# A change to a kernel

A Trainium2 kernel in raw Bass. Each change is traced through the code before it is run; then its result is given, and at the end why.

## The inputs

From the reference program:

~~~python
D_MODEL = 1024
BATCH = 1
SEQ = 256
DEPTH = 2
N_A_LAYERS = DEPTH // 2
N_B_LAYERS = DEPTH - N_A_LAYERS
N_DENSE = (DEPTH + 1) // 2
N_MOE = DEPTH // 2
D_RNN = D_MODEL
RNN_BLOCKS = 8
RNN_BLOCK_W = D_RNN // RNN_BLOCKS
CONV_W = 4
LRU_C = 8.0
HEAD_DIM = 64
N_Q_HEADS = D_MODEL // HEAD_DIM
N_KV_HEADS = 4
GROUP = N_Q_HEADS // N_KV_HEADS
WINDOW = 128
BLOCK = 128
ROPE_THETA = 10000.0
D_FF = 3 * D_MODEL
N_EXPERTS = 8
TOP_K = 2
D_FF_EXPERT = 7 * D_MODEL // 2
EPS = 1e-6
F32 = jnp.float32
kernel_name = "hybrid_rglru_yoco_swa_sink_moe"
~~~

The reference program's inputs, by name, type and shape:

~~~text
x: float32 [1, 256, 1024]
c: float32 [1, 1024]
positions: int32 [1, 256]
ada_w: float32 [2, 1024, 6144]
ada_b: float32 [2, 6144]
mix_norm: float32 [2, 1024]
ffn_norm: float32 [2, 1024]
a_w_in: float32 [1, 1024, 2048]
a_conv_w: float32 [1, 4, 1024]
a_conv_b: float32 [1, 1024]
a_gx_w: float32 [1, 8, 128, 128]
a_gx_b: float32 [1, 1024]
a_ga_w: float32 [1, 8, 128, 128]
a_ga_b: float32 [1, 1024]
a_lambda: float32 [1, 1024]
a_w_out: float32 [1, 1024, 1024]
kv_norm: float32 [1024]
kv_ada_w: float32 [1024, 2048]
kv_ada_b: float32 [2048]
w_kv: float32 [1024, 512]
k_norm: float32 [64]
b_w_q: float32 [1, 1024, 1024]
b_q_norm: float32 [1, 64]
b_sinks: float32 [1, 16]
b_w_o: float32 [1, 1024, 1024]
f_w_gu: float32 [1, 1024, 6144]
f_w_down: float32 [1, 3072, 1024]
m_router: float32 [1, 1024, 8]
m_w_gu: float32 [1, 8, 1024, 7168]
m_w_down: float32 [1, 8, 3584, 1024]
~~~

## The kernel

This version passes the check below. Parts that the changes do not touch are left out, as marked.

~~~python
import math
from contextlib import ExitStack
import concourse.bass as bass
from concourse import mybir
F32 = mybir.dt.float32
I32 = mybir.dt.int32
F32R = mybir.dt.float32r
ALU = mybir.AluOpType
ACT = mybir.ActivationFunctionType
AX = mybir.AxisListType
P = 128
D = 1024
SEQ = 256
KC = D // P
# ... lines 15 to 18 left out
HD = 64
NH = D // HD
NKV = 4
EPS = 1e-6
LRU_C = 8.0
CAP = 128
NBLK = -(-SEQ // CAP)
RING = 7
WB = 4
SLOT = 4096
UC = 512
PAIRS_DENSE = D_FF // (2 * P)
# ... lines 31 to 35 left out
class Signal:
    def __init__(self, sem):
        self.sem, self.n = sem, 0
    def up(self, ins):
        ins.then_inc(self.sem, 1)
        self.n += 1
def build(nc, x, c, positions, inv_freq, ada_w, ada_b, mix_norm, ffn_norm, a_w_in, a_conv_w, a_conv_b,
# ... lines 43 to 45 left out
    with ctx:
        def sb(name, shape, dt=F32):
            return ctx.enter_context(nc.sbuf_tensor(name, shape, dt))
        def sem(name):
            return ctx.enter_context(nc.semaphore(name))
        ring = [sb(f"ring{i}", [P, SLOT]) for i in range(RING)]
        xT = sb("xT", [P, KC, SEQ])
        A = sb("A", [P, KC, SEQ])
        cols = sb("cols", [P, 224])
        mod = sb("mod", [P, 112])
        aff = sb("aff", [P, 40])
        gate1 = sb("gate1", [P, 32])
        cact = sb("cact", [P, 8])
# ... lines 59 to 64 stand in the diff
        before = sb("before", [P, P])
        mask = sb("mask", [P, 3 * P])
        iota = sb("iota", [P, NBLK * CAP])
        rms = sb("rms", [P, SEQ])
        rstd = sb("rstd", [P, SEQ])
# ... lines 70 to 97 left out
        bank = [ctx.enter_context(nc.psum_tensor(f"bank{i}", [P, 512], F32)) for i in range(8)]
        with ExitStack() as region:
            def shared(name, shape, dt=F32):
                return region.enter_context(nc.sbuf_tensor(name, shape, dt))
            H = shared("H", [P, KC, SEQ])
            G = shared("G", [P, KC, SEQ])
            B = shared("B", [P, KC, SEQ])
            C = shared("C", [P, KC, SEQ])
            Dd = shared("Dd", [P, KC, SEQ])
            dup = shared("dup", [P, 1024])
            PT = shared("PT", [P, 2, 512])
            rtmp = shared("rtmp", [P, UC])
            kT = shared("kT", [P, NKV, SEQ])
            vt = shared("vt", [P, NB, NKV * HD])
# ... lines 112 to 123 stand in the diff
            xh = shared("xh", [P, 2, KC, CAP], F32R)
            xl = shared("xl", [P, 2, KC, CAP], F32R)
            hs = shared("hs", [P, UC])
            hh = shared("hh", [P, 4, CAP], F32R)
# ... lines 128 to 130 left out
        ada_acc = lambda v: (sqb if v % 4 < 2 else qw)[:, v % 2, :]
# ... lines 132 to 145 left out
        gates, pos, msk = rt[:, 9, :, 0:E], rt[:, 10, :, 0:E], rt[:, 11, :, 0:E]
        CA_BIAS, CA_MIX = 0, 112
        CB = P
        CB_FFN, CB_KVN, CB_CONVW, CB_CONVB, CB_GXB, CB_GAB, CB_LAM, CB_C = (
# ... lines 150 to 154 left out
        ring_full = [sem(f"ring_full{i}") for i in range(RING)]
        consts = sem("consts")
# ... lines 157 to 162 stand in the diff
        ada_mm = sem("ada_mm")
        ada_done = sem("ada_done")
        cact_ready = sem("cact_ready")
# ... lines 166 to 168 left out
        x_new = sem("x_new")
        sq_done = sem("sq_done")
        stat_mm = sem("stat_mm")
        rms_done = sem("rms_done")
        xn_done = sem("xn_done")
        h_done = sem("h_done")
        conv_done = sem("conv_done")
        lam_a = sem("lam_a")
        lam_d = sem("lam_d")
        lru_a = sem("lru_a")
        lru_var = sem("lru_var")
        lru_beta = sem("lru_beta")
        mix_done = sem("mix_done")
        fx_ready = sem("fx_ready")
        fh_ready = sem("fh_ready")
        fl_ready = sem("fl_ready")
        dhi_ready = sem("dhi_ready")
        dlo_ready = sem("dlo_ready")
        dense_used = sem("dense_used")
# ... lines 188 to 256 left out
        def cols_of(w, c0):
            src = w.rearrange("(k p) n -> p k n", p=P)[:, :, c0:c0 + UC]
            return [(lambda s: s[:, 0:KC * UC].rearrange("p (k n) -> p k n", k=KC), src)]
# ... lines 260 to 269 left out
        def unit(name, parts, used_by):
            name_of[name] = len(units)
            units.append(parts)
# ... lines 273 to 283 stand in the diff
                for t in range(GROUPS):
                    for kind in ("g", "u"):
# ... lines 286 to 300 left out
        dense_steps = list(step_order(PAIRS_DENSE))
# ... lines 302 to 308 left out
        def dense_pair_time(n):
            return next((dense_steps[m][0] for m in range(n + 1, DSTEPS) if dense_steps[m][1] == 0), PAIRS_DENSE)
        def ada_beside(t):
            n = ADA_IN_DENSE
# ... lines 313 to 333 stand in the diff
            if t % 2:
# ... lines 335 to 348 stand in the diff
            s = (u - U0) % RING
            sofar[s] += 16 * len(units[u])
            full_at.append((s, sofar[s]))
# ... lines 352 to 354 left out
        for u in range(U0, len(units)):
            s = (u - U0) % RING
            sofar[s] += 16 * len(units[u])
            full_at.append((s, sofar[s]))
# ... lines 359 to 374 stand in the diff
            reg = eng.alloc_register(f"job_{eng.engine.name}")
            eng.reg_mov(reg, E)
            most = eng.value_load(cnt_i[0:1, E:E + 1], min_val=0, max_val=SEQ)
            with eng.If(most > CAP):
                with eng.Fori(0, E) as e:
                    n = eng.value_load(cnt_i[0:1, bass.ds(e, 1)], min_val=0, max_val=SEQ)
                    for b in range(1, NBLK):
                        with eng.If(n > b * CAP):
                            j = eng.snap(reg, min_val=E, max_val=E * NBLK)
                            job(j, e, b, **how)
                            eng.reg_add(reg, reg, 1)
        def dense_raw(t, part):
            row = part if part < 4 else 2 * (t % 2) + part - 4
            s = full_at[name_of[("gu", t) if part < 4 else ("down", t // 2)]][0]
# ... lines 389 to 394 stand in the diff
                (pa_rows, 112, mix_norm.rearrange("l n -> (l n)")), (pb_rows, 0, ffn_norm.rearrange("l n -> (l n)")),
                (pb_rows, 16, kv_norm), (pb_rows, 24, a_conv_w[0].rearrange("l n -> (l n)")),
# ... lines 397 to 401 left out
        def _(sp):
# ... lines 403 to 406 left out
            for u, parts in enumerate(units):
# ... lines 408 to 410 left out
                for dst, src in parts:
                    sp.dma_start(dst(ring[s]), src).then_inc(ring_full[s], 16)
            sp.wait_ge(y_added, 16 * E)
            def job(j, e, blk=0):
                gu = m_w_gu[0][bass.ds(e, 1)].rearrange("o r n -> (o r) n")
                down = m_w_down[0][bass.ds(e, 1)].rearrange("o r n -> (o r) n")
                for i, (kind, t) in enumerate(job_units):
                    sp.wait_ge(lo_ready, j * STEPS + (4 * (i - RING) + 4))
                    for dst, src in moe_part(gu, down, kind, t):
                        sp.dma_start(dst(ring[i % RING]), src).then_inc(ring_full[i % RING], 16)
# ... lines 421 to 430 left out
        def _(pool):
# ... lines 432 to 448 left out
            do(nc.gpsimd.iota(iota_i[:, :], pattern=[[1, NBLK * CAP]], base=0, channel_multiplier=0))
            do(nc.gpsimd.tensor_copy(iota[:, :], iota_i[:, :]))
# ... lines 451 to 456 stand in the diff
                    nc.gpsimd.tensor_scalar(pick(n, e), iota[:, 0:CAP], rank[:, 0, n, e:e + 1], None,
# ... lines 458 to 466 left out
            def scatter(e):
# ... lines 468 to 472 left out
                nc.gpsimd.indirect_dma_start(
                    out=out[0], out_offset=bass.IndirectOffsetOnAxis(ap=lst_i[:, e:e + 1], axis=0),
                    in_=y[:, :], in_offset=None, compute_op=ALU.add).then_inc(y_added, 16)
# ... lines 476 to 485 left out
        def _(act):
            step = Signal(act_step)
            def then(ins, signal=None):
                s = signal or step
                s.up(ins)
                act.wait_ge(s.sem, s.n)
# ... lines 492 to 496 left out
            act.dma_start(inv_bc[:, :], inv_freq.to_broadcast([P, HD // 2])).then_inc(misc_in, 16)
            act.dma_start(kg[:, :], k_norm[None, :].to_broadcast([P, HD])).then_inc(misc_in, 16)
            act.dma_start(qg[:, :], b_q_norm.to_broadcast([P, HD])).then_inc(misc_in, 16)
            act.dma_start(sinks[:, :], b_sinks.to_broadcast([P, NH])).then_inc(misc_in, 16)
            act.dma_start(rt_w[:, :, :], m_router[0].rearrange("(k p) e -> p k e", p=P)).then_inc(misc_in, 16)
            act.wait_ge(consts, CONSTS)
# ... lines 503 to 514 stand in the diff
                        act.wait_ge(xn_done, 4 * q + k // 2 + 1)
                        then(nc.scalar.activation(dst[:, k, :], A[:, k, :], ACT.Identity, scale=aff[:, a0 + k:a0 + k + 1],
                                                  bias=mod[:, sh0 + k:sh0 + k + 1]), h_sig)
            norm(0, [(H, 0, 0)])
            la = Signal(lam_a)
            then(nc.scalar.activation(lru[:, 0, :], cols[:, CB_LAM:CB_LAM + 8], ACT.Abs), la)
# ... lines 521 to 566 stand in the diff
                    after(act, gl_ready, m)
                    for i in range(2):
                        nc.scalar.activation(silu[:, i, :], bank[i][:, 0:SEQ], ACT.Silu).then_inc(silu_done, 1)
                if (part == 1 and t) or (m == PAIRS_DENSE - 1 and part == 4):
                    act.wait_ge(hid_done, m + 1)
                    nc.scalar.activation(gh[:, m % 2, :, :], silu[:, :, :], ACT.Copy).then_inc(gh_ready, 1)
# ... lines 573 to 576 left out
            then(nc.scalar.activation(cos2[:, :, 0:32], turn[:, :, :], ACT.Sin, scale=-1.0, bias=half_pi[:, 0:1]), ra)
            norm(2, [(H, 16, 48), (C, 24, 64)])
# ... lines 579 to 585 stand in the diff
                if T >= 2:
                    act.wait_ge(ss_done, T - 1)
                then(nc.scalar.activation(sqb[:, T % 2, 0:w], bank[a % 2][:, 0:w], ACT.Square), qs)
            def roots(T):
                nh = 4 if T < 2 else 8
                act.wait_ge(ss_done, T + 1)
                then(nc.scalar.activation(ssq[:, T % 2, 0:nh], ssq[:, T % 2, 0:nh], ACT.Sqrt, scale=1.0 / HD,
                                          bias=eps[:, 0:1]), rq)
# ... lines 594 to 639 left out
            def take(g, b, signal, at):
                act.wait_ge(signal, at)
                for i in range(2):
                    nc.scalar.activation(xh[:, b, 4 * i:4 * i + 4, :],
                                         bank[3 + 3 * i][:, :].rearrange("p (k s) -> p k s", k=4),
                                         ACT.Copy).then_inc(xh_ready, 1)
            def xrow_out(n):
                act.wait_ge(xrow_tp, n + 1)
                row = (y, xg)[n]
                for i in range(2):
                    ins = nc.scalar.activation(row[:, 512 * i:512 * i + 512], bank[3 + 3 * i][:, :], ACT.Copy)
                    ins.then_inc(xrow_done, 1)
# ... lines 652 to 676 left out
            for n, (kind, e, t, part) in enumerate(moe_steps):
                q = GROUPS * e + t
                if part == 0:
                    slot, at = full_at[U0 + n // 4]
                    act.wait_ge(ring_full[slot], at)
                if n >= WB:
                    act.wait_ge(step_used, n - WB + 1)
                nc.scalar.activation(whi[:, n % WB, :], moe_raw(n), ACT.Copy).then_inc(hi_ready, 1)
# ... lines 685 to 700 left out
            def job(j, e, blk=0):
                take(j, 0, xg_mm, j + (2 - E))
                for n, (kind, _, t, part) in enumerate(job_steps):
                    if part == 0:
                        i = n // 4
                        act.wait_ge(ring_full[i % RING],
                                    j * per_job + (sofar[i % RING] - E * per_job + 16 * (i // RING + 1)))
                    act.wait_ge(step_used, j * STEPS + (n - WB + 1))
                    nc.scalar.activation(whi[:, n % WB, :], moe_raw(n), ACT.Copy).then_inc(hi_ready, 1)
# ... lines 710 to 718 left out
                nc.scalar.activation(selT[:, :], bank[7][:, 0:SEQ], ACT.Copy).then_inc(selT_ready, 1)
# ... lines 720 to 722 left out
        def _(dve):
            step = Signal(dve_step)
            v_ = nc.vector
            def then(ins, signal=None):
                s = signal or step
                s.up(ins)
                dve.wait_ge(s.sem, s.n)
            dve.wait_ge(par_tp, 1)
            then(v_.tensor_copy(cols[:, 0:P + NB_ROWS], bank[5][:, 0:P + NB_ROWS]), Signal(cols_ready))
            xs = Signal(x_new)
# ... lines 733 to 737 left out
            def affine(a0, sc0, g0, signal=None):
                then(v_.scalar_tensor_tensor(out=aff[:, a0:a0 + 8], in0=mod[:, sc0:sc0 + 8], scalar=1.0,
                                             in1=cols[:, g0:g0 + 8], op0=ALU.add, op1=ALU.mult), signal)
# ... lines 741 to 748 stand in the diff
                w = ring[slot][:, 0:KC * UC].rearrange("p (k n) -> p k n", k=KC)[:, k, :]
                if k == 0:
                    if v >= 4:
                        dve.wait_ge(ada_mm, v - 3)
                    dve.wait_ge(ring_full[slot], at)
# ... lines 754 to 760 stand in the diff
                                      ALU.add), ad)
                if v == 3:
                    affine(0, 8, CA_MIX, mr)
                elif v == 5:
                    gate(0, 16)
                elif v == 9:
                    affine(8, 32, CB_FFN, mr)
                elif v == 11:
                    gate(1, 40)
                elif v == 15:
                    affine(16, 56, CB_KVN)
                elif v == 19:
                    affine(24, 72, CA_MIX + 8, mr)
                elif v == 21:
                    gate(2, 80)
                elif v == 25:
                    affine(32, 96, CB_FFN + 8, mr)
                elif v == 27:
                    gate(3, 104)
            xn = Signal(xn_done)
            def norm(q):
                dve.wait_ge(rms_done, q + 1)
                then(v_.reciprocal(rstd[:, :], rms[:, :]))
                for i in range(4):
# ... lines 785 to 797 stand in the diff
            then(v_.tensor_scalar(lru[:, 4, :], lru[:, 2, :], -1.0, None, ALU.add))
            then(v_.tensor_scalar(lru[:, 5, :], lru[:, 4, :], 0.0, None, ALU.is_equal))
            then(v_.tensor_tensor(lru[:, 4, :], lru[:, 4, :], lru[:, 5, :], ALU.add))
# ... lines 801 to 818 left out
            for edge, op in ((3.1415925, ALU.min), (-3.1415925, ALU.max)):
                last = v_.tensor_scalar(ang[:, :, :], ang[:, :, :], edge, None, op)
                if op == ALU.min:
# ... lines 822 to 856 stand in the diff
                    between(T - T0)
                    dve.wait_ge(acc_full[T % 2], T // 2 + 1)
                    for a in range(2):
                        k = 2 * (T - T0) + a
                        ins = v_.scalar_tensor_tensor(out=xT[:, k, :], in0=bank[T % 2][:, SEQ * a:SEQ * a + SEQ],
                                                      scalar=gate1[:, 8 * g + k:8 * g + k + 1], in1=xT[:, k, :],
                                                      op0=ALU.mult, op1=ALU.add)
                        if a == 0:
# ... lines 865 to 886 stand in the diff
                        dve.wait_ge(silu_done, 2 * m + i + 1)
                        ins = v_.tensor_tensor(silu[:, i, :], silu[:, i, :], bank[i][:, SEQ:2 * SEQ], ALU.mult)
                    ins.then_inc(hid_done, 1)
                if (part == 1 and t) or (m == PAIRS_DENSE - 1 and part == 4):
                    dve.wait_ge(gh_ready, m + 1)
                    v_.tensor_tensor(gl[:, m % 2, :, :], silu[:, :, :], gh[:, m % 2, :, :].bitcast(F32),
                                     ALU.subtract).then_inc(gl_ready, 1)
# ... lines 894 to 901 left out
            dve.wait_ge(dense_used, DSTEPS)
# ... lines 903 to 910 left out
            then(v_.tensor_scalar(sin2[:, :, 0:32], sin2[:, :, 32:64], -1.0, None, ALU.mult))
# ... lines 912 to 918 stand in the diff
                q_ = qw[:, T % 2, 0:w].rearrange("p (h d) -> p h d", d=HD)
                dve.wait_ge(qsq_done, T + 1)
                if k_task:
# ... lines 922 to 925 left out
                ins = v_.tensor_tensor(q_, ps, gain, ALU.mult)
                ins.then_inc(acc_free[a % 2], 1)
                dve.wait_ge(acc_free[a % 2], ACC_FREE_AT[a])
# ... lines 929 to 967 left out
            for h in range(NH):
                if h + 2 < NH:
# ... lines 970 to 976 stand in the diff
            R = lambda i: rt[:, i, :, 0:E]
# ... lines 978 to 1007 left out
            def select(g, e, blk):
                after(dve, xg_mm, g)
                for n in range(NB):
                    ins = v_.tensor_scalar(sel[:, n, :], iota[:, blk * CAP:(blk + 1) * CAP],
                                           rt[:, 10, n, bass.ds(e, 1)], rt[:, 11, n, bass.ds(e, 1)],
                                           ALU.is_equal, ALU.mult)
                ins.then_inc(sel_ready, 1)
            def rest(g, b):
                for i in range(2):
                    dve.wait_ge(xh_ready, g * 2 + (i + 1))
                    v_.tensor_tensor(xl[:, b, 4 * i:4 * i + 4, :],
                                     bank[3 + 3 * i][:, :].rearrange("p (k s) -> p k s", k=4),
                                     xh[:, b, 4 * i:4 * i + 4, :].bitcast(F32), ALU.subtract).then_inc(xl_ready, 1)
            def hidden_lo(q, hi=hh, lo=hl):
                dve.wait_ge(hh_ready, q + 1)
                v_.tensor_tensor(lo[:, :, :], bank[2][:, :].rearrange("p (i s) -> p i s", i=4),
                                 hi[:, :, :].bitcast(F32), ALU.subtract).then_inc(hl_ready, 1)
            def product(q, at):
                dve.wait_ge(step_used, at)
# ... lines 1027 to 1063 left out
            def job(j, e, blk=0):
                select(j + (1 - E), e, blk)
                for b in range(NB):
                    ins = v_.tensor_scalar(selg[:, b, :], iota[:, blk * CAP:(blk + 1) * CAP],
                                           rt[:, 10, b, bass.ds(e, 1)], rt[:, 9, b, bass.ds(e, 1)],
                                           ALU.is_equal, ALU.mult)
                ins.then_inc(selg_ready, 1)
                rest(j, 0)
                for n, (kind, _, t, part) in enumerate(job_steps):
                    dve.wait_ge(hi_ready, j * STEPS + (n + 1))
                    v_.tensor_tensor(wlo[:, n % WB, :], moe_raw(n), whi[:, n % WB, :].bitcast(F32),
                                     ALU.subtract).then_inc(lo_ready, 1)
# ... lines 1076 to 1083 left out
                for n in range(NB):
                    dve.wait_ge(orow_in, j * 32 + (16 * (n + 1) - 32 * E))
                    for i in range(2):
                        dve.wait_ge(back_mm, j * 4 + (2 * n + i + 1 - 4 * E))
                        half = slice(512 * i, 512 * i + 512)
                        then_x(v_.tensor_tensor(sg, bank[(2, 3, 6, 7)[2 * n + i]][:, :], g2row[:, half], ALU.mult),
                               j * 4 + (2 * n + i + 1 - 4 * E))
                        v_.tensor_tensor(orow[:, half], orow[:, half], sg, ALU.add).then_inc(orow_done, 1)
                        dve.wait_ge(orow_done, j * 4 + (2 * n + i + 1 - 4 * E))
                dve.wait_ge(orow_out, j * 32 + (32 - 32 * E))
            def then_x(ins, at):
                ins.then_inc(orow_mul, 1)
                dve.wait_ge(orow_mul, at)
            more_jobs(dve, job)
        @block.tensor
        def _(pe):
            mm = nc.tensor.matmul
# ... lines 1101 to 1113 left out
            def arrived(name):
                s, at = full_at[name_of[name]]
                pe.wait_ge(ring_full[s], at)
                return ring[s]
            def columns(name):
                return arrived(name)[:, 0:KC * UC].rearrange("p (k n) -> p k n", k=KC)
            tasks = [0]
            def acc_bank():
                T = tasks[0]
                tasks[0] += 1
# ... lines 1124 to 1150 stand in the diff
                for tk in range(2):
                    T, b = acc_bank()
                    for a in range(2):
                        i = 2 * tk + a
                        for k in range(KC):
                            if ready is not None and tk == 0 and a == 0:
                                pe.wait_ge(ready, r0 + k + 1)
                            last = mm(b[:, SEQ * a:SEQ * a + SEQ], w[:, k, i * P:(i + 1) * P], src[:, k, :],
# ... lines 1159 to 1186 stand in the diff
                mm(o, hi, xs[1], start=False, stop=False, skip_group_check=True)
                return mm(o, lo, xs[0], start=False, stop=stop, skip_group_check=True)
            for n, (t, part) in enumerate(dense_steps):
# ... lines 1190 to 1193 left out
                pe.wait_ge(dlo_ready, n + 1)
                if part < 4:
                    for a in range(2):
                        k = 2 * part + a
                        if t == 0:
                            pe.wait_ge(fl_ready, k + 1)
                        for c in range(4):
                            half, i = c // 2, c % 2
# ... lines 1202 to 1209 left out
                last.then_inc(dense_used, 1)
# ... lines 1211 to 1217 left out
            for n in range(NB):
                T, b = acc_bank()
                for k in range(KC):
                    if n == 0:
                        pe.wait_ge(h_done, 8 + k + 1)
                    last = mm(b[:, :], H[:, k, n * P:(n + 1) * P], w_kv_[:, k, :], start=k == 0, stop=k == KC - 1)
                last.then_inc(acc_full[T % 2], 1)
            def to_T(T):
# ... lines 1226 to 1228 left out
                for i in range(4):
                    src = (kdup[:, T, :, :, :].rearrange("p h t d -> p (h t d)") if T < 2 else qw[:, T % 2, :])
# ... lines 1231 to 1233 left out
            pe.wait_ge(h_done, 24)
            for hf in range(2):
                wq = columns(("q", hf))
                for n in range(NB):
# ... lines 1238 to 1240 left out
                    last.then_inc(acc_full[T % 2], 1)
# ... lines 1242 to 1244 left out
            def scores(h):
                lo, k, g = HD * (h % 2), h // 2, h // (NH // NKV)
# ... lines 1247 to 1447 left out
~~~

## The check

Each version is built for the chip and then run in the instruction-level simulator with its race detector on. The run must end, and the outputs must be finite and agree with the reference within bounds. A version can fail by a data race, a semaphore race, a deadlock, NaN or inf, wrong values, a read of memory that it has not written, or a refusal by the build. The simulator fills memory that was never written with NaN and refuses most reads of bytes that still belong to an earlier tile.

## Change 1, to the kernel above

~~~diff
--- before.py
+++ after.py
@@ -59,6 +59,7 @@
         lru = sb("lru", [P, 8, 8])
         s8 = lru[:, 7, :]
         eps = sb("eps", [P, 1])
+        idle = sb("idle", [P, 1])
         ident = sb("ident", [P, P])
         ones = sb("ones", [P, P])
         mean_w = sb("mean_w", [P, P])
@@ -112,12 +113,12 @@
             sqb = shared("sqb", [P, 2, UC])
             qw = shared("qw", [P, 2, UC])
         with ExitStack() as region:
+            dhi = shared("dhi", [P, WB, 1024], F32R)
             fh = shared("fh", [P, KC, SEQ], F32R)
-            dhi = shared("dhi", [P, WB, 1024], F32R)
+            fl = shared("fl", [P, KC, SEQ], F32R)
             dlo = shared("dlo", [P, WB, 1024], F32R)
             gh = shared("gh", [P, 2, 2, SEQ], F32R)
             gl = shared("gl", [P, 2, 2, SEQ], F32R)
-            fl = shared("fl", [P, KC, SEQ], F32R)
         with ExitStack() as region:
             whi = shared("whi", [P, WB, 1024], F32R)
             wlo = shared("wlo", [P, WB, 1024], F32R)
@@ -157,6 +158,14 @@
         par_tp = sem("par_tp")
         cols_ready = sem("cols_ready")
         x_tp = sem("x_tp")
+        xb_full = sem("xb_full")
+        gate_full = sem("gate_full")
+        gate_free = sem("gate_free")
+        yb_full = sem("yb_full")
+        yb_free = sem("yb_free")
+        out_full = sem("out_full")
+        pool_step = sem("pool_step")
+        pool_sum = sem("pool_sum")
         acc_full = [sem(f"acc_full{b}") for b in range(2)]
         acc_free = [sem(f"acc_free{b}") for b in range(2)]
         ada_sum = sem("ada_sum")
@@ -273,11 +282,19 @@
             last_use.append(used_by)
         def task_end(T):
             return acc_full[T % 2], ACC_FULL_AT[T]
-        ACC_FULL_AT = {T: T // 2 + 1 for T in range(30)}
+        ACC_FULL_AT = {T: T // 2 + 1 for T in range(10)}
         ADA_IN_DENSE = 15
-        ADA_ON_PE = 1
+        ADA_ON_PE = (0, 1)
+        ADA_ON_POOL = (5, 7, 9)
+        ADA3_ON_DVE = KC // 2
+        def pool_sum_at(v):
+            return sum(u <= v for u in ADA_ON_POOL)
         def ada_sum_at(v):
-            return v + 1 if v < ADA_ON_PE else v
+            return v + 1 - sum(u <= v for u in ADA_ON_PE + ADA_ON_POOL)
+        def ada_used(v):
+            if v in ADA_ON_PE or v == 3:
+                return ada_mm, v + 1
+            return (pool_sum, pool_sum_at(v)) if v in ADA_ON_POOL else (ada_sum, ada_sum_at(v))
         def moe_order(experts):
             prev = None
             for e in range(experts):
@@ -313,21 +330,24 @@
             return range(10 + n * t // PAIRS_DENSE, 10 + n * (t + 1) // PAIRS_DENSE)
         def ada_unit(v):
             w, v0 = (ada_w[0], 0) if v < 12 else (kv_ada_w, 12) if v < 16 else (ada_w[1], 16)
-            unit(("ada", v), cols_of(w, (v - v0) * UC), (ada_mm, v + 1) if v == ADA_ON_PE else (ada_sum, ada_sum_at(v)))
+            unit(("ada", v), cols_of(w, (v - v0) * UC), ada_used(v))
         for v in range(4):
             ada_unit(v)
-        for i in range(3):
-            unit(("in", i), cols_of(a_w_in[0], i * UC), task_end(2 * i + 1))
+        for i in range(2):
+            unit(("in", i), cols_of(a_w_in[0], i * UC), (xb_full, 2 * i + 2))
+        ada_unit(4)
         unit("gates", [
             (lambda s: s[:, 0:1024].rearrange("p (k n) -> p k n", k=8), a_ga_w[0].rearrange("b c d -> c b d")),
             (lambda s: s[:, 1024:2048].rearrange("p (k n) -> p k n", k=8), a_gx_w[0].rearrange("b c d -> c b d"))],
-            task_end(13))
-        for v in range(4, 6):
+            (gate_full, KC))
+        ada_unit(5)
+        for i in range(2):
+            unit(("in", 2 + i), cols_of(a_w_in[0], (2 + i) * UC), (yb_full, 2 * i + 2))
+        for v in (6, 7):
             ada_unit(v)
-        unit(("in", 3), cols_of(a_w_in[0], 3 * UC), task_end(15))
         for i in range(2):
-            unit(("out", i), cols_of(a_w_out[0], i * UC), task_end(17 + 2 * i))
-        for v in range(6, 10):
+            unit(("out", i), cols_of(a_w_out[0], i * UC), (out_full, 2 * i + 2))
+        for v in (8, 9):
             ada_unit(v)
         for t in range(PAIRS_DENSE):
             unit(("gu", t), gate_up_of(f_w_gu[0], D_FF, t), (dlo_ready, dense_steps.index((t, 3)) + 1))
@@ -335,14 +355,14 @@
                 unit(("down", t // 2), down_of(f_w_down[0], t // 2), (dlo_ready, dense_steps.index((t, 5)) + 1))
             for v in ada_beside(t):
                 ada_unit(v)
-        unit("kv", cols_of(w_kv, 0), task_end(21))
+        unit("kv", cols_of(w_kv, 0), task_end(1))
         ada_unit(25)
         for i in range(2):
-            unit(("q", i), cols_of(b_w_q[0], i * UC), task_end(23 + 2 * i))
+            unit(("q", i), cols_of(b_w_q[0], i * UC), task_end(3 + 2 * i))
         for v in (26, 27):
             ada_unit(v)
         for i in range(2):
-            unit(("o", i), cols_of(b_w_o[0], i * UC), task_end(27 + 2 * i))
+            unit(("o", i), cols_of(b_w_o[0], i * UC), task_end(7 + 2 * i))
         U0 = len(units)
         full_at, sofar = [], [0] * RING
         for u in range(U0):
@@ -359,16 +379,14 @@
         job_units = [job_steps[n][:3:2] for n in range(0, STEPS, 4)]
         assert len(job_units) == UNITS and UNITS % RING == 0 and len(moe_steps) == E * STEPS
         per_job = 16 * UNITS // RING
-        acc_tasks = 30
-        ACC_FREE_AT = {T: T // 2 + 1 for T in range(16)} | {T: 9 + (T - 20) // 2 for T in range(20, 26)}
+        acc_tasks = 10
+        ACC_FREE_AT = {T: T // 2 + 1 for T in range(6)}
         def after(eng, sem, v):
             if not isinstance(v, int) or v > 0:
                 eng.wait_ge(sem, v)
         def wait_free(eng, T):
-            if 16 <= T < 20:
-                eng.wait_ge(x_new, 4 + T - 16 + 1)
-            elif T >= 26:
-                eng.wait_ge(x_new, 12 + T - 26 + 1)
+            if T >= 6:
+                eng.wait_ge(x_new, 12 + T - 6 + 1)
             else:
                 eng.wait_ge(acc_free[T % 2], ACC_FREE_AT[T])
         def more_jobs(eng, job, **how):
@@ -389,6 +407,11 @@
             return ring[s][:, 1024 * row:1024 * (row + 1)]
         def moe_raw(n):
             return ring[(n // 4) % RING][:, 1024 * (n % 4):1024 * (n % 4 + 1)]
+        xb_bank = lambda T: bank[T % 2]
+        yb_bank = lambda T: bank[(6, 7, 0, 1)[T]]
+        gate_bank = lambda k: bank[(4, 5)[k % 2]]
+        out_half = lambda a: bank[4 + a // 2][:, SEQ * (a % 2):SEQ * (a % 2) + SEQ]
+        stat_bank = lambda q: bank[0 if q == 1 else 4]
         CONSTS = 14
         rows = [(pb_rows, 88, c[0]),
                 (pa_rows, 0, ada_b[0]), (pa_rows, 48, kv_ada_b), (pa_rows, 64, ada_b[1]),
@@ -451,6 +474,23 @@
             do(nc.gpsimd.iota(tok_i[:, :, :], pattern=[[P, NB], [0, E]], base=0, channel_multiplier=1))
             do(nc.gpsimd.tensor_copy(tg[:, :, :, 0], tok_i[:, :, :]))
             assert made.n == CONSTS
+            step = Signal(pool_step)
+            def then(ins):
+                step.up(ins)
+                pool.wait_ge(pool_step, step.n)
+            pool.wait_ge(cact_ready, 1)
+            for v in ADA_ON_POOL:
+                slot, at = full_at[name_of[("ada", v)]]
+                w = ring[slot][:, 0:KC * UC].rearrange("p (k n) -> p k n", k=KC)
+                pool.wait_ge(ada_mm, v - 3)
+                pool.wait_ge(ring_full[slot], at)
+                then(nc.gpsimd.tensor_scalar(ada_acc(v), w[:, 0, :], cact[:, 0:1], None, ALU.mult))
+                for k in range(1, KC):
+                    then(nc.gpsimd.tensor_scalar(rtmp[:, :], w[:, k, :], cact[:, k:k + 1], None, ALU.mult))
+                    ins = nc.gpsimd.tensor_tensor(ada_acc(v), ada_acc(v), rtmp[:, :], ALU.add)
+                    if k < KC - 1:
+                        then(ins)
+                ins.then_inc(pool_sum, 1)
             pool.wait_ge(rank_ready, 1)
             for e in range(E):
                 for n in range(NB):
@@ -503,12 +543,15 @@
             act.wait_ge(cols_ready, 1)
             then(nc.scalar.activation(cact[:, :], cols[:, CB_C:CB_C + 8], ACT.Silu), Signal(cact_ready))
             h_sig, sqs, rmss = Signal(h_done), Signal(sq_done), Signal(rms_done)
+            def table(func):
+                then(nc.scalar.activation(idle[:, :], eps[:, :], func))
             def norm(q, affines):
+                table(ACT.Sqrt)
                 for i in range(4):
                     act.wait_ge(x_new, 4 * q + i + 1)
                     then(nc.scalar.activation(B[:, 2 * i:2 * i + 2, :], xT[:, 2 * i:2 * i + 2, :], ACT.Square), sqs)
                 act.wait_ge(stat_mm, q + 1)
-                then(nc.scalar.activation(rms[:, :], bank[4][:, 0:SEQ], ACT.Sqrt, bias=eps[:, 0:1]), rmss)
+                then(nc.scalar.activation(rms[:, :], stat_bank(q)[:, 0:SEQ], ACT.Sqrt, bias=eps[:, 0:1]), rmss)
                 act.wait_ge(mod_ready, q + 1)
                 for dst, a0, sh0 in affines:
                     for k in range(KC):
@@ -521,46 +564,46 @@
             then(nc.scalar.activation(lru[:, 1, :], lru[:, 0, :], ACT.Exp, scale=-1.0), la)
             act.wait_ge(lam_d, 1)
             then(nc.scalar.activation(lru[:, 3, :], lru[:, 2, :], ACT.Ln), la)
-            def gelu(T, i):
-                act.wait_ge(acc_full[T % 2], T // 2 + 1)
-                ins = nc.scalar.activation(B[:, 2 * i:2 * i + 2, :], bank[T % 2][:, :].rearrange("p (a n) -> p a n", a=2),
-                                           ACT.Gelu_apprx_tanh)
-                ins.then_inc(acc_free[T % 2], 1)
-                act.wait_ge(acc_free[T % 2], T // 2 + 1)
-            gelu(4, 0)
-            gelu(5, 1)
+            table(ACT.Sigmoid)
+            act.wait_ge(lam_d, 2)
+            gf, ls, bt, yf = Signal(gate_free), Signal(lru_a), Signal(lru_beta), Signal(yb_free)
             for k in range(KC):
-                T = 6 + k
-                act.wait_ge(acc_full[T % 2], T // 2 + 1)
-                then(nc.scalar.activation(A[:, k, :], bank[T % 2][:, 0:SEQ], ACT.Sigmoid,
+                act.wait_ge(gate_full, k + 1)
+                then(nc.scalar.activation(A[:, k, :], gate_bank(k)[:, 0:SEQ], ACT.Sigmoid,
                                           bias=cols[:, CB_GAB + k:CB_GAB + k + 1]))
-                ins = nc.scalar.activation(G[:, k, :], bank[T % 2][:, SEQ:2 * SEQ], ACT.Sigmoid,
-                                           bias=cols[:, CB_GXB + k:CB_GXB + k + 1])
-                ins.then_inc(acc_free[T % 2], 1)
-                act.wait_ge(acc_free[T % 2], T // 2 + 1)
-            act.wait_ge(lam_d, 2)
-            ls = Signal(lru_a)
-            for k in range(KC):
+                then(nc.scalar.activation(G[:, k, :], gate_bank(k)[:, SEQ:2 * SEQ], ACT.Sigmoid,
+                                          bias=cols[:, CB_GXB + k:CB_GXB + k + 1]), gf)
                 then(nc.scalar.activation(Dd[:, k, :], A[:, k, :], ACT.Tanh, scale=s8[:, k:k + 1]))
             for k in range(KC):
                 then(nc.scalar.activation(A[:, k, :], A[:, k, :], ACT.Exp, scale=s8[:, k:k + 1]), ls)
-            gelu(14, 2)
-            gelu(15, 3)
-            bt = Signal(lru_beta)
+            table(ACT.Sqrt)
             for k in range(KC):
                 act.wait_ge(lru_var, k + 1)
                 then(nc.scalar.activation(Dd[:, k, :], Dd[:, k, :], ACT.Sqrt, scale=-1.0), bt)
+            table(ACT.Gelu_apprx_tanh)
+            for i in range(4):
+                act.wait_ge(yb_full, i + 1)
+                then(nc.scalar.activation(B[:, 2 * i:2 * i + 2, :], yb_bank(i)[:, :].rearrange("p (a n) -> p a n", a=2),
+                                          ACT.Gelu_apprx_tanh), yf)
+            def dense_hi(n):
+                t, part = dense_steps[n]
+                if part == 0 or (part == 4 and t % 2 == 0):
+                    slot, at = full_at[name_of[("gu", t) if part == 0 else ("down", t // 2)]]
+                    act.wait_ge(ring_full[slot], at)
+                if n >= WB:
+                    act.wait_ge(dense_used, n - WB + 1)
+                else:
+                    act.wait_ge(mix_done, KC)
+                nc.scalar.activation(dhi[:, n % WB, :], dense_raw(t, part), ACT.Copy).then_inc(dhi_ready, 1)
+            for n in range(WB):
+                dense_hi(n)
             norm(1, [])
             for k in range(KC):
                 act.wait_ge(fx_ready, k + 1)
                 nc.scalar.activation(fh[:, k, :], A[:, k, :], ACT.Copy).then_inc(fh_ready, 1)
             for n, (t, part) in enumerate(dense_steps):
-                if part == 0 or (part == 4 and t % 2 == 0):
-                    slot, at = full_at[name_of[("gu", t) if part == 0 else ("down", t // 2)]]
-                    act.wait_ge(ring_full[slot], at)
                 if n >= WB:
-                    act.wait_ge(dense_used, n - WB + 1)
-                nc.scalar.activation(dhi[:, n % WB, :], dense_raw(t, part), ACT.Copy).then_inc(dhi_ready, 1)
+                    dense_hi(n)
                 m = t - 1 if part < 4 else t
                 if (part == 0 and t) or (m == PAIRS_DENSE - 1 and part == 4):
                     act.wait_ge(dense_used, dense_steps.index((m, 3)) + 1)
@@ -579,7 +622,7 @@
             qs, rq, qk = Signal(qsq_done), Signal(rq_done), Signal(qkT_done)
             def squares(T):
                 w = 256 if T < 2 else UC
-                a = 20 + T
+                a = T
                 act.wait_ge(acc_full[a % 2], a // 2 + 1)
                 if T == 1:
                     act.wait_ge(ada_mm, 26)
@@ -741,8 +784,8 @@
             def gate(i, g0):
                 then(v_.tensor_scalar(gate1[:, 8 * i:8 * i + 8], mod[:, g0:g0 + 8], 1.0, None, ALU.add))
             asum = Signal(ada_sum)
-            def ada_chunks(v):
-                for k in range(KC):
+            def ada_chunks(v, lo=0, hi=KC):
+                for k in range(lo, hi):
                     ada_chunk(v, k)
             def ada_chunk(v, k):
                 slot, at = full_at[name_of[("ada", v)]]
@@ -754,7 +797,7 @@
                     then(v_.tensor_scalar(ada_acc(v), w, cact[:, 0:1], None, ALU.mult))
                 else:
                     then(v_.scalar_tensor_tensor(out=ada_acc(v), in0=w, scalar=cact[:, k:k + 1], in1=ada_acc(v),
-                                                 op0=ALU.mult, op1=ALU.add), asum if k == KC - 1 else None)
+                                                 op0=ALU.mult, op1=ALU.add), asum if k == (ADA3_ON_DVE if v == 3 else KC) - 1 else None)
             def ada(v):
                 dve.wait_ge(ada_mm, v + 1)
                 then(v_.tensor_tensor(mod[:, 4 * v:4 * v + 4], bank[2 + v % 2][:, 0:4], cols[:, 4 * v:4 * v + 4],
@@ -785,13 +828,14 @@
                     then(v_.tensor_tensor(A[:, 2 * i:2 * i + 2, :], xT[:, 2 * i:2 * i + 2, :],
                                           rstd[:, None, :].to_broadcast([P, 2, SEQ]), ALU.mult), xn)
             dve.wait_ge(cact_ready, 1)
-            ada_chunks(0)
             norm(0)
+            ada(0)
             ada_chunks(2)
-            ada(0)
-            ada_chunks(3)
-            for v in range(1, 4):
+            ada(1)
+            ada_chunks(3, 0, ADA3_ON_DVE)
+            for v in range(2, 4):
                 ada(v)
+            ada_chunks(4)
             ld = Signal(lam_d)
             dve.wait_ge(lam_a, 2)
             then(v_.tensor_scalar(lru[:, 2, :], lru[:, 1, :], 1.0, None, ALU.add), ld)
@@ -822,35 +866,39 @@
                     then(last)
             then(last, Signal(rope_d))
             cv = Signal(conv_done)
-            for k in range(KC):
-                T, half = k // 2, bank[(k // 2) % 2][:, SEQ * (k % 2):SEQ * (k % 2) + SEQ]
-                if k % 2 == 0:
-                    dve.wait_ge(acc_full[T % 2], T // 2 + 1)
+            var, mxd = Signal(lru_var), Signal(mix_done)
+            def conv(k):
+                T, half = k // 2, xb_bank(k // 2)[:, SEQ * (k % 2):SEQ * (k % 2) + SEQ]
+                dve.wait_ge(xb_full, T + 1)
                 w = [cols[:, CB_CONVW + 8 * t + k:CB_CONVW + 8 * t + k + 1] for t in range(4)]
                 then(v_.tensor_scalar(C[:, k, :], half, w[3], cols[:, CB_CONVB + k:CB_CONVB + k + 1], ALU.mult, ALU.add))
                 for lag in (1, 2, 3):
-                    ins = v_.scalar_tensor_tensor(out=C[:, k, lag:], in0=half[:, 0:SEQ - lag], scalar=w[3 - lag],
-                                                  in1=C[:, k, lag:], op0=ALU.mult, op1=ALU.add)
-                    if lag < 3:
-                        then(ins)
-                    elif k % 2 == 0:
-                        then(ins, cv)
-                    else:
-                        ins.then_inc(acc_free[T % 2], 1)
-                        dve.wait_ge(acc_free[T % 2], T // 2 + 1)
-                        if T < 2:
-                            ada_chunks(4 + T)
-            var, mxd = Signal(lru_var), Signal(mix_done)
+                    then(v_.scalar_tensor_tensor(out=C[:, k, lag:], in0=half[:, 0:SEQ - lag], scalar=w[3 - lag],
+                                                 in1=C[:, k, lag:], op0=ALU.mult, op1=ALU.add), cv if lag == 3 else None)
+            def gated(k):
+                dve.wait_ge(gate_free, k + 1)
+                then(v_.tensor_tensor(G[:, k, :], G[:, k, :], C[:, k, :], ALU.mult))
+            for k in range(4):
+                conv(k)
+            ada(4)
+            for k in range(4, 8):
+                conv(k)
+                if k % 2:
+                    ada_chunks(6, 0, 3) if k == 5 else ada_chunks(6, 3)
+            for k in range(KC):
+                gated(k)
+            for v in (5, 6):
+                ada(v)
             for k in range(KC):
                 dve.wait_ge(lru_a, k + 1)
                 then(v_.tensor_tensor(lt[:, k % 2, :], A[:, k, :], A[:, k, :], ALU.mult))
                 then(v_.scalar_tensor_tensor(out=Dd[:, k, :], in0=lt[:, k % 2, :], scalar=1.0, in1=Dd[:, k, :],
                                              op0=ALU.add, op1=ALU.mult), var)
             for k in range(KC):
-                then(v_.tensor_tensor(G[:, k, :], G[:, k, :], C[:, k, :], ALU.mult))
                 dve.wait_ge(lru_beta, k + 1)
                 then(v_.tensor_tensor(G[:, k, :], G[:, k, :], Dd[:, k, :], ALU.mult))
                 then(v_.tensor_tensor_scan(C[:, k, :], A[:, k, :], G[:, k, :], 0.0, ALU.mult, ALU.add))
+                dve.wait_ge(yb_free, k // 2 + 1)
                 then(v_.tensor_tensor(C[:, k, :], C[:, k, :], B[:, k, :], ALU.mult), mxd)
             def residual(T0, g, between=lambda i: None):
                 for T in range(T0, T0 + 4):
@@ -865,22 +913,38 @@
                             then(ins)
                         else:
                             then(ins, xs)
-            for v in range(4, 6):
+            def dense_lo(n):
+                dve.wait_ge(dhi_ready, n + 1)
+                v_.tensor_tensor(dlo[:, n % WB, :], dense_raw(*dense_steps[n]), dhi[:, n % WB, :].bitcast(F32),
+                                 ALU.subtract).then_inc(dlo_ready, 1)
+            ada(7)
+            ada_chunks(8)
+            for n in range(WB):
+                dense_lo(n)
+            for v in (8, 9):
                 ada(v)
-            residual(16, 0, lambda i: ada_chunks(6 + i))
-            for v in range(6, 10):
-                ada(v)
-            norm(1)
             for k in range(KC):
-                v_.tensor_scalar(A[:, k, :], A[:, k, :], aff[:, 8 + k:9 + k], mod[:, 24 + k:25 + k],
-                                 ALU.mult, ALU.add).then_inc(fx_ready, 1)
-            for k in range(KC):
-                dve.wait_ge(fh_ready, k + 1)
-                v_.tensor_tensor(fl[:, k, :], A[:, k, :], fh[:, k, :].bitcast(F32), ALU.subtract).then_inc(fl_ready, 1)
+                dve.wait_ge(out_full, k // 2 + 1)
+                then(v_.scalar_tensor_tensor(out=xT[:, k, :], in0=out_half(k), scalar=gate1[:, k:k + 1],
+                                             in1=xT[:, k, :], op0=ALU.mult, op1=ALU.add), xs if k % 2 else None)
+            dve.wait_ge(rms_done, 2)
+            then(v_.reciprocal(rstd[:, :], rms[:, :]))
+            def normed(i):
+                then(v_.tensor_tensor(A[:, 2 * i:2 * i + 2, :], xT[:, 2 * i:2 * i + 2, :],
+                                      rstd[:, None, :].to_broadcast([P, 2, SEQ]), ALU.mult))
+            normed(0)
+            for i in range(4):
+                for k in (2 * i, 2 * i + 1):
+                    v_.tensor_scalar(A[:, k, :], A[:, k, :], aff[:, 8 + k:9 + k], mod[:, 24 + k:25 + k],
+                                     ALU.mult, ALU.add).then_inc(fx_ready, 1)
+                if i < 3:
+                    normed(i + 1)
+                for k in (2 * i, 2 * i + 1):
+                    dve.wait_ge(fh_ready, k + 1)
+                    v_.tensor_tensor(fl[:, k, :], A[:, k, :], fh[:, k, :].bitcast(F32), ALU.subtract).then_inc(fl_ready, 1)
             for n, (t, part) in enumerate(dense_steps):
-                dve.wait_ge(dhi_ready, n + 1)
-                v_.tensor_tensor(dlo[:, n % WB, :], dense_raw(t, part), dhi[:, n % WB, :].bitcast(F32),
-                                 ALU.subtract).then_inc(dlo_ready, 1)
+                if n >= WB:
+                    dense_lo(n)
                 m = t - 1 if part < 4 else t
                 if (part == 0 and t) or (m == PAIRS_DENSE - 1 and part == 4):
                     for i in range(2):
@@ -912,7 +976,7 @@
             norm(2)
             ss, rp = Signal(ss_done), Signal(rope_done)
             def qk(T):
-                k_task, n, a = T < 2, T % 2, 20 + T
+                k_task, n, a = T < 2, T % 2, T
                 nh = 4 if k_task else 8
                 w = nh * HD
                 ps = bank[a % 2][:, 0:w].rearrange("p (h d) -> p h d", d=HD)
@@ -970,7 +1034,7 @@
                     scores(h + 2)
                 probs(h)
             dve.wait_ge(qk_tp, 6)
-            residual(26, 2, lambda i: ada_chunks(26 + i) if i < 2 else None)
+            residual(6, 2, lambda i: ada_chunks(26 + i) if i < 2 else None)
             norm(3)
             for v in (26, 27):
                 ada(v)
@@ -1124,27 +1188,35 @@
                 if T >= 2:
                     wait_free(pe, T - 2)
                 return T, bank[T % 2]
-            def stats(q):
-                for k in range(KC):
-                    if k % 2 == 0:
-                        pe.wait_ge(sq_done, 4 * q + k // 2 + 1)
-                    last = mm(bank[4][:, 0:SEQ], mean_w[:, :], B[:, k, :], start=k == 0, stop=k == KC - 1)
-                last.then_inc(stat_mm, 1)
+            def stats(q, pairs=range(4)):
+                for i in pairs:
+                    pe.wait_ge(sq_done, 4 * q + i + 1)
+                    for k in (2 * i, 2 * i + 1):
+                        last = mm(stat_bank(q)[:, 0:SEQ], mean_w[:, :], B[:, k, :], start=k == 0, stop=k == KC - 1)
+                if k == KC - 1:
+                    last.then_inc(stat_mm, 1)
+            def ada_direct(v, k0, stop):
+                w = columns(("ada", v))
+                for i in range(UC // P):
+                    for k in range(k0, KC):
+                        last = mm(bank[2 + v % 2][:, i:i + 1], w[:, k, i * P:(i + 1) * P], cact[:, k:k + 1],
+                                  start=k == k0 and i == 0, stop=stop and k == KC - 1, skip_group_check=True)
+                return last
             def ada(v):
                 if v >= 2:
                     pe.wait_ge(ada_done, v - 1)
-                if v == ADA_ON_PE:
-                    w = columns(("ada", v))
-                    for i in range(UC // P):
-                        for k in range(KC):
-                            last = mm(bank[2 + v % 2][:, i:i + 1], w[:, k, i * P:(i + 1) * P], cact[:, k:k + 1],
-                                      start=k == 0, stop=k == KC - 1)
-                    last.then_inc(ada_mm, 1)
+                if v in ADA_ON_PE:
+                    ada_direct(v, 0, True).then_inc(ada_mm, 1)
                     return
-                pe.wait_ge(ada_sum, ada_sum_at(v))
+                if v == 3:
+                    ada_direct(v, ADA3_ON_DVE, False)
+                if v in ADA_ON_POOL:
+                    pe.wait_ge(pool_sum, pool_sum_at(v))
+                else:
+                    pe.wait_ge(ada_sum, ada_sum_at(v))
                 for i in range(UC // P):
                     last = mm(bank[2 + v % 2][:, i:i + 1], ada_acc(v)[:, i * P:(i + 1) * P], ones[:, 0:1],
-                              start=True, stop=True)
+                              start=v != 3, stop=True, skip_group_check=v == 3)
                 last.then_inc(ada_mm, 1)
             def project(name, src, ready=None, r0=0):
                 w = columns(name)
@@ -1159,28 +1231,76 @@
                                       start=k == 0, stop=k == KC - 1)
                     last.then_inc(acc_full[T % 2], 1)
             stats(0)
+            pe.wait_ge(cact_ready, 1)
             for v in range(4):
                 ada(v)
-            for i in range(3):
-                project(("in", i), H, h_done if i == 0 else None)
-            w = arrived("gates")
-            for k in range(KC):
-                T, b = acc_bank()
-                if k % 2 == 0:
-                    pe.wait_ge(conv_done, k // 2 + 1)
-                else:
-                    wait_free(pe, k // 2)
-                mm(b[:, 0:SEQ], w[:, k * P:(k + 1) * P], C[:, k, :], start=True, stop=True)
-                mm(b[:, SEQ:2 * SEQ], w[:, 1024 + k * P:1024 + (k + 1) * P], C[:, k, :], start=True,
-                   stop=True).then_inc(acc_full[T % 2], 1)
-            project(("in", 3), H)
-            for v in range(4, 6):
+            def pairs(name, tk, b, src, first=False):
+                w = columns(name)
+                for a in range(2):
+                    i = 2 * tk + a
+                    for k in range(KC):
+                        if first and a == 0:
+                            pe.wait_ge(h_done, k + 1)
+                        last = mm(b[:, SEQ * a:SEQ * a + SEQ], w[:, k, i * P:(i + 1) * P], src[:, k, :],
+                                  start=k == 0, stop=k == KC - 1)
+                return last
+            def mix_in(T):
+                if T >= 2:
+                    pe.wait_ge(conv_done, 2 * (T - 1))
+                pairs(("in", T // 2), T % 2, xb_bank(T), H, T == 0).then_inc(xb_full, 1)
+            def side_in(T):
+                if T >= 2:
+                    pe.wait_ge(conv_done, KC)
+                pairs(("in", 2 + T // 2), T % 2, yb_bank(T), H).then_inc(yb_full, 1)
+            def gates(k):
+                w = arrived("gates")
+                pe.wait_ge(conv_done, k + 1)
+                if k >= 2:
+                    pe.wait_ge(gate_free, k - 1)
+                mm(gate_bank(k)[:, 0:SEQ], w[:, k * P:(k + 1) * P], C[:, k, :], start=True, stop=True)
+                mm(gate_bank(k)[:, SEQ:2 * SEQ], w[:, 1024 + k * P:1024 + (k + 1) * P], C[:, k, :], start=True,
+                   stop=True).then_inc(gate_full, 1)
+            def mix_out(a, k):
+                w = columns(("out", a // 4))
+                i = a % 4
+                return mm(out_half(a), w[:, k, i * P:(i + 1) * P], C[:, k, :], start=k == 0 and a % 2 == 0,
+                          stop=k == KC - 1, skip_group_check=True)
+            mix_in(0)
+            mix_in(1)
+            ada(4)
+            mix_in(2)
+            for k in range(2):
+                gates(k)
+            mix_in(3)
+            for k in range(2, 4):
+                gates(k)
+            side_in(0)
+            for k in range(4, 6):
+                gates(k)
+            side_in(1)
+            for k in range(6, KC):
+                gates(k)
+            for v in (5, 6):
                 ada(v)
-            for i in range(2):
-                project(("out", i), C, mix_done if i == 0 else None)
-                for v in (6 + 2 * i, 7 + 2 * i):
-                    ada(v)
-            stats(1)
+            side_in(2)
+            side_in(3)
+            ada(7)
+            pe.wait_ge(yb_free, 2)
+            for k in range(KC - 2):
+                pe.wait_ge(mix_done, k + 1)
+                for a in range(KC):
+                    mix_out(a, k)
+            for v in (8, 9):
+                ada(v)
+            pe.wait_ge(mix_done, KC)
+            for a in range(KC):
+                mix_out(a, KC - 2)
+                last = mix_out(a, KC - 1)
+                if a % 2:
+                    last.then_inc(out_full, 1)
+                if a % 2 and a > 2:
+                    stats(1, [a // 2 - 1])
+            stats(1, [3])
             def stationary_split(o, w, xs, start, stop):
                 hi, lo = dhi[:, w[0], w[1]:w[1] + P], dlo[:, w[0], w[1]:w[1] + P]
                 mm(o, hi, xs[0], start=start, stop=False, skip_group_check=True)
~~~

### Trace

**Step 1. Hunks in order.**
- `idle` [P,1] is added.
- Overlay region 2 is reordered: dhi, fh, fl, dlo, gh, gl.
- Eight semaphores are added.
- Accumulator tasks shrink from 30 to 10. Ada chunks 5, 7, 9 go to Pool, 0 and 1 to PE, and 3 is split between DVE and PE.
- The ring unit order and release conditions change.
- `ACC_FREE_AT` and `wait_free` are renumbered.
- Bank maps `xb_bank`, `yb_bank`, `gate_bank`, `out_half`, `stat_bank` are added.
- Pool gets an ada loop through `rtmp`.
- ACT gets `table` calls, a new LRU order, and `dense_hi` for four steps before `norm(1)`.
- DVE gets partial chunks, `conv`, `gated`, early `dense_lo`, an inline residual and interleaved fx/fl.
- PE gets `stats` by pairs, `ada_direct`, and a new mixer order.

**Step 2. Overlay bytes.** Region 1 in KiB: H 0-8, G 8-16, B 16-24, C 24-32, Dd 32-40, dup 40-44, PT 44-48, rtmp 48-50, kT 50-54, vt 54-56, sqb 56-60, qw 60-64. Region 2: dhi 0-16 (H, G), fh 16-24 (B), fl 24-32 (C), dlo 32-48 (Dd, dup, PT), gh 48-52, gl 52-56. The ada accumulators in sqb and qw stay clear. `idle` holds four bytes; the total cannot be formed.

**Step 3. Can early dhi hit a live H or G?** ACT waits `mix_done, KC`. DVE raises the eighth after `dve.wait_ge(yb_free, 4)`, and ACT raises that after `yb_full` 4, which completes PE's last H read. G's last reader is the scan, waited before. So dhi is ordered. dlo starts after `dhi_ready`; Dd's last reader is DVE itself, each read followed by a wait. Closed.

**Step 4. fl over C, fh over B.** PE reads C through the last `mix_out`. DVE writes fl after `rms_done` 2, which follows `stat_mm` 2, raised by the later `stats(1, [3])`. ACT writes fh after its own `stat_mm` wait, so PE's B reads are over. gh over rtmp: PE `ada(9)` waited `pool_sum` 3, DVE `ada(9)` gives `mod_ready` 2, and ACT waits for that in `norm(1)`. Ordered.

**Step 5. Sum counts.** `ada_sum_at`: v=2 gives 3-2=1, v=3 gives 2, v=4 gives 3, v=6 gives 4, v=8 gives 5, v=10 gives 6. DVE raises asum on 2, 3 (at k=3), 4, 6, 8 in that order. Pool gives 1, 2, 3 for 5, 7, 9. They agree. Chunk 3's slot is released by `ada_mm` 4, behind both PE's direct reads and `ada_sum` 2.

**Step 6. Ring order and deadlock.** Units: 0-3 ada0-3, 4-5 in0-1, 6 ada4, 7 gates, 8 ada5, 9-10 in2-3, 11-12 ada6-7, 13-14 out0-1, 15-16 ada8-9, 17 gu0. Releases:
- u7 `ada_mm` 1
- u8 `ada_mm` 2
- u9 `ada_sum` 1
- u10 `ada_mm` 4
- u11 `xb_full` 2
- u12 `xb_full` 4
- u13 `ada_sum` 3
- u14 `gate_full` 8
- u15 `pool_sum` 1
- u16 `yb_full` 2
- u17 `yb_full` 4

DVE needs u11 between conv 5 and conv 6; PE has raised `xb_full` 2 before that. `gates` and in2 arrive before their uses. gu0 depends only on side inputs, not on out, so ACT's early `dense_hi` cannot block `out_full`.

**Step 7. PE against DVE and ACT.** PE `ada(4)` needs `ada_done` 3 and `ada_sum` 3, both before conv. `mix_in(2)` needs `conv_done` 2; `mix_in(3)` needs 4. DVE's `ada(4)` sits after conv 3 and needs `ada_mm` 5, issued by PE before `mix_in(2)`. `side_in(0)` needs `conv_done` 8, which needs `xb_full` 4, already issued. PE `ada(6)` needs `ada_done` 5 (DVE `ada(4)`); PE `ada(7)` needs 6, from DVE `ada(5)`, before the LRU loop. PE `ada(8)` follows `mix_done` 6 and needs `ada_done` 7 and `ada_sum` 5; DVE makes them after mix. `ada(9)` needs `ada_done` 8, DVE `ada(7)`. No cycle.

**Step 8. PSUM banks.** Gate banks 4, 5: ACT's stats read of bank 4 precedes `h_done`, and later reuse waits `gate_free, k - 1`. Side banks 6, 7 are read by gelu; `mix_out` waits `yb_free, 2`. Side banks 0, 1 follow `conv_done` 8. Out banks 4, 5 follow `mix_done` 1, which follows `gate_free` 8. `stat_bank(1)` is bank 0, written after `sq_done` 5, after gelu on ACT. DVE reads bank 4 after `out_full` 1 while PE writes 5 to 7. No two engines share a bank.

**Step 9. Written bits.** `ada_direct` starts only at i=0, first k. Per the Trainium skill's PSUM page the start clears the whole bank across the quadrants, so columns 1 to 3 overwrite first and then add. For v=3 the last matmul has `start=v != 3` false and adds the DVE half: k 0-3 plus k 4-7. In `mix_out`, k=0 a=0 clears, a=1 overwrites on clear bits, and k=1..7 accumulate; no other start comes to those banks. The bank 0 stats group starts once at k=0 and stops at k=7.

**Step 10. Pool.** SBUF operands only. `cact` is covered by `cact_ready`. acc(5) and acc(9) share sqb[1]; 9 waits `ada_mm` 6, ada(5)'s matmul. Inside, each rtmp write and sum is waited. Does the unwaited k=7 add of chunk 5 still read rtmp when chunk 7 writes it? A waited k=0 Pool instruction lies between. The Trainium skill's GPSIMD page says cores are unsynchronised, but that k=0 instruction, issued after the add, is waited for before chunk 7 writes rtmp, so this write-after-read holds. Hidden DVE rope lines could use rtmp; not shown.

**Step 11. Values and late tasks.** A gets sigmoid, Dd gets tanh of it, then A gets exp; each is waited. `gated` moves G*C ahead of the beta product, and the scan overwrites C after `gate_free` proves PE's gate read finished. DVE raises `x_new` four times, reaching 8. fx follows a waited `normed`; fl waits `fh_ready`, itself after `fx_ready`. Tasks: kv 0-1, q 2-5, o 6-9. `residual(6)` waits `acc_full[0]` 4, the fourth on that bank. PE's kv tasks follow `h_done` 9, hence `norm(2)`, so banks 0 and 1 are idle.

**Step 12. Table calls.** `idle` is only written, from `eps`, after `consts`, with each write waited. Gelu, Sqrt and Sigmoid of 1e-6 are finite.

**Step 13. Weighing.** No fault was met. The riskiest access is dhi written over H and G before `norm(1)`, closed by `act.wait_ge(mix_done, KC)`. The remaining doubt lies in the Pool's rtmp reuse and in lines left out. The forecast is a pass.

Verdict before the run: it passes the check (chance of passing: 82 in 100).

### Result

The version deadlocked.

~~~text
DeadlockException: Deadlock detected!
simulate(): machine quiescent with 56 timeline(s) still parked — deadlock:
  core 0 I-10315: parked on SemWait { wait: SyncWait { sync_type: semaphore, id: 138, ant_name: Some("h_done"), wait_mode: sem_ge_imm, wait_value: Some(9), wait_reg: None }, receive_overhead_ns: 29 }
  core 0 I-1453: parked on SemWait { wait: SyncWait { sync_type: semaphore, id: 137, ant_name: Some("xn_done"), wait_mode: sem_ge_imm, wait_value: Some(9), wait_reg: None }, receive_overhead_ns: 8 }
  core 0 I-179: parked on SemWait { wait: SyncWait { sync_type: semaphore, id: 123, ant_name: Some("acc_full1"), wait_mode: sem_ge_imm, wait_value: Some(1), wait_reg: None }, receive_overhead_ns: 0 }
[cut]
~~~

## Trying a fix

I-1453 is parked on `xn_done` at 9. That is the ACT engine's wait `4 * q + k // 2 + 1` in `norm(2)` with k=0. Only DVE raises `xn_done`, four times per call of its `norm`. Change 1 replaced DVE's `norm(1)` by `normed`, whose `then` has no signal and so raises `dve_step`. DVE's `norm(0)` therefore ends at 4 and `norm(2)` at 8, and 9 never comes. `h_done` 9 (I-10315) is PE's wait in the kv tasks, which follow that affine. `acc_full1` 1 (I-179) fits the ring release of "kv" by `task_end(1)`. The rest of the message is cut. The repair must restore four increments in `normed`; this also serves `norm(3)`, which waits for 13 to 16, without renumbering ACT's formula. The printed `x_new`, `rms_done`, `stat_mm` and `sq_done` counts still agree.

~~~diff
--- before.py
+++ after.py
@@ -932,5 +932,5 @@
             def normed(i):
                 then(v_.tensor_tensor(A[:, 2 * i:2 * i + 2, :], xT[:, 2 * i:2 * i + 2, :],
-                                      rstd[:, None, :].to_broadcast([P, 2, SEQ]), ALU.mult))
+                                      rstd[:, None, :].to_broadcast([P, 2, SEQ]), ALU.mult), xn)
             normed(0)
             for i in range(4):
~~~

With `xn` passed, `normed` raises `xn_done` to 8, `norm(2)` to 12 and `norm(3)` to 16, which are the counts that ACT waits for. DVE still waits after each product, now on `xn_done` in place of `dve_step`, so its order is unchanged. No space or semaphore is added. The risk is a second fault in attention or the experts, which the deadlock hid, or a left-out line that still counts the old tasks. A pass is likely. Chance of passing: 86 in 100.

The patched version passed the check.

The run confirms that the restored `xn` signal cures the fault: the ACT and PE waits of the later phases are met and the outputs agree (the patched version was not run on a chip). DVE's order is unchanged, because `then` waited after each product before too, so nothing of the change is given up. The run does not prove which line issued I-179. ACT's own call of `norm` for q=3 stands in left-out lines: the counts 13 to 16 follow from the printed formula only if that call is given affines. No other printed place shows the same slip.

## Why change 1 failed

The rule comes from the code: on a semaphore that is never cleared, a wait for an absolute count needs increments that add up to it, from its own phase and the earlier ones together, including a phase in which nobody waits. ACT's `norm(1, [])` has no affines and so never reads the count, but the formula in ACT's later `norm` calls still counts four increments for it. Before the change, DVE's call `norm(1)` gave them. A chip would hang too, since nothing else printed raises `xn_done`; this was not run.

The trace in hindsight. No step counted `xn_done`. Step 11 is where it belonged: it says "DVE raises `x_new` four times, reaching 8" and "fx follows a waited `normed`", but never asks which semaphore `normed` raises. It then says "PE's kv tasks follow `h_done` 9, hence `norm(2)`" and assumes that 9 is reached. Step 1 listed the "inline residual" without noting that the call `norm(1)` was gone and its `xn` signal with it.

Step 7's "No cycle" holds for the mixer lines it traces, but a missing increment needs no cycle, and the later norms were not counted. Step 7 also misplaces one signal: it says that DVE makes `ada_done` 7 and `ada_sum` 5 after mix, but `ada_done` 7 comes from DVE's `ada(6)` before the LRU loops, and of the two only `ada_sum` 5, from `ada_chunks(8)`, comes after mix. Step 7 is also wrong that `side_in(0)` needs `conv_done` 8: the guard `if T >= 2:` gives that wait only to `side_in(2)` and `side_in(3)`. Neither slip bears on the deadlock.

Three printed places would have shown the fault: `ALU.mult), xn)` in `norm`, the same expression without `xn` in `normed`, and ACT's `4 * q + k // 2 + 1` at q=2. The ring releases of step 6 and the `ada_sum` counts of step 5 recount correctly.

To carry over. When a shared helper call is replaced by inline code, list every semaphore the helper raised and recount its running total against the absolute waits of later phases, even if the replaced phase itself does not wait on it.
